# A change to a kernel

A Trainium2 kernel in Tile. Each change is traced through the code before it is run; then its result is given, and at the end why.

## The inputs

From the reference program:

~~~python
D_MODEL = 1024
BATCH = 1
SEQ = 256
DEPTH = 2
MEM_LEN = 256
HEAD_DIM = 64
N_SB_HEADS = 8
N_FOX_HEADS = 8
N_MEM_HEADS = 4
MEM_HEAD_DIM = 128
SB_W = N_SB_HEADS * HEAD_DIM
FOX_W = N_FOX_HEADS * HEAD_DIM
MEM_W = N_MEM_HEADS * MEM_HEAD_DIM
N_BRANCH = 3
IN_W = 3 * SB_W + 3 * FOX_W + N_FOX_HEADS + MEM_W
D_FF = ((8 * D_MODEL // 3 + 127) // 128) * 128
Q_BLOCK = 128
RMS_EPS = 1e-6
N_A_LAYERS = DEPTH // 2
N_B_LAYERS = DEPTH - N_A_LAYERS
CONV_WIDTH = 3
D_FF_2 = 2816
N_HEADS = 8
QK_NOPE_DIM = 128
QK_ROPE_DIM = 64
V_HEAD_DIM = 128
Q_LORA_RANK = 512
KV_LORA_RANK = 256
ROPE_THETA = 10000.0
_drawn_inputs = setup_inputs
def setup_inputs(seed=0):
    out = dict(first_inputs(seed))
    for name, value in second_inputs(seed + 1).items():
        if name != "x":
            out[name + "_2"] = value
    return out
def setup_inputs(seed=0):
    import zlib
    import numpy as np
    out = dict(_drawn_inputs(seed))
    spreads = {}
    factors = {'mem_norm_g': 4.584,
     'b_gate': 5.597,
     'a_mix_norm_2': 3.342,
     'b_mix_norm_2': 8.0,
     'b_q_norm_2': 8.0,
     'kv_in_norm_2': 8.0,
     'kv_norm_2': 8.0,
     'ffn_norm_2': 5.321,
     'final_norm_2': 2.793}
    for name, (base, spread) in spreads.items():
        noise = np.random.default_rng([zlib.crc32(name.encode()), seed]).standard_normal(out[name].shape)
        drawn = base * np.exp(spread * noise) if base else spread * noise
        out[name] = __import__('jax').numpy.asarray(drawn.astype(out[name].dtype))
    for name, factor in factors.items():
        out[name] = (out[name] * factor).astype(out[name].dtype)
    return out
~~~

## The kernel

This version passes the check below. Parts that the changes do not touch are left out, as marked.

~~~python
# ... lines 1 to 5 stand in the diff
from concourse import mybir
F32 = mybir.dt.float32
F32R = mybir.dt.float32r
AF = mybir.ActivationFunctionType
ALU = mybir.AluOpType
AX = mybir.AxisListType
PSUM = bass.MemoryType.PSUM
DRAM = bass.MemoryType.DRAM
P = 128
D = 1024
S = 256
NT = 2
KD = D // P
DFF = 2816
KF = DFF // P
DEPTH = 2
EPS = 1e-6
NEG = -1.0e30
def _by_k(w):
    return w.reshape(w.shape[0] // P, P, w.shape[1])
# ... lines 26 to 48 left out
def _gains(I):
    rows = []
    for l in range(DEPTH):
        rows += [I["ffn1_pre_g"][l], I["ffn1_post_g"][l], I["mix_pre_g"][l], I["mix_post_g"][l],
                 I["ffn2_pre_g"][l], I["ffn2_post_g"][l]]
    rows += [I["mem_norm_g"], I["a_mix_norm_2"][0], I["ffn_norm_2"][0], I["ffn_norm_2"][1], I["final_norm_2"]]
    rows.append(np.concatenate([I["b_q_norm_2"][0], I["kv_norm_2"], np.zeros(256, np.float32)]))
    return np.stack(rows)
# ... lines 57 to 59 left out
def _per_partition(I):
    cols = [I["a_conv_2"][0].reshape(3, 8, P).transpose(2, 1, 0).reshape(P, 24)]
    for l in range(DEPTH):
        cols.append(I["ffn_conv_2"][l].reshape(3, 44, P).transpose(2, 1, 0).reshape(P, 132))
    bf = np.zeros((P, DEPTH), np.float32)
    bf[:8] = I["b_forget"].T
    cols.append(bf)
    cols += [g.reshape(KD, P).T for g in (I["kv_in_norm_2"], I["b_mix_norm_2"][0])]
    return np.ascontiguousarray(np.concatenate(cols, axis=1))
PP_ACONV, PP_FCONV, PP_BF, PP_KV, PP_Q, PP_N = 0, 24, 288, 290, 298, 306
def _consts():
    i = np.arange(P)
    after = (i[:, None] > i[None, :])
# ... lines 73 to 80 left out
C_AFTER, C_ONES, C_STRICT, C_CMASK, C_COS, C_SIN, C_N = 0, 128, 256, 384, 512, 576, 640
class Act:
    def __init__(self, prog, nk):
        n = -(-nk // 4)
        self.hi = [prog.t4(F32R, "acth") for _ in range(n)]
        self.lo = [prog.t4(F32R, "actl") for _ in range(n)]
    def h(self, k, ts=slice(0, S)):
        return self.hi[k // 4][:, k % 4, ts]
    def l(self, k, ts=slice(0, S)):
        return self.lo[k // 4][:, k % 4, ts]
    def part(self, k, n, t):
        ts = slice(t * P, t * P + P)
        return [x[k // 4][:, k % 4:k % 4 + n, ts] for x in (self.hi, self.lo)]
    def blocks(self, k, n):
        return [x[k // 4][:, k % 4:k % 4 + n] for x in (self.hi, self.lo)]
class Task:
    def __init__(self, gen, due):
        self.gen, self.due, self.alive = gen, due, True
class Program:
    NW = 8
    NB4 = 18
    NB2 = 13
    NR = 5
# ... lines 104 to 116 stand in the diff
        self.nc, self.tc, self.stop = nc, tc, stop
        self.sources = {}
        pool = lambda name, **kw: ctx.enter_context(tc.tile_pool(name=name, bufs=1, **kw))
        self.cp, self.wp, self.ap_, self.sp = pool("const"), pool("w"), pool("act"), pool("work")
        self.pm, self.pz, self.pt = [pool(n, space=PSUM) for n in ("pmm", "pz", "ptr")]
        self.dp = pool("dram", space=DRAM)
        self.now, self.tasks, self.inside, self.scales = 0.0, [], False, []
    def spawn(self, gen, delay=0):
        t = Task(gen, self.now + delay)
        self.tasks.append(t)
        self.pump()
        return t
    def step(self, t):
        self.inside = True
        try:
            t.due = max(self.now, t.due) + next(t.gen)
        except StopIteration:
            t.alive = False
            self.tasks.remove(t)
# ... lines 136 to 151 left out
    def join(self, *tasks):
        self.until(lambda: not any(t is not None and t.alive for t in tasks))
    def following(self, task, gen):
        yield from self.wait(task)
        yield from gen
    def wait(self, *tasks):
        while any(t.alive for t in tasks):
            yield 400
# ... lines 160 to 163 left out
    def col(self, n, name):
        return self.sp.tile([P, n], F32, tag="col", bufs=16, name=name)
# ... lines 166 to 176 left out
    def take(self, src, i, parts=1):
        nc, w = self.nc, src.shape[2]
        raw = self.wp.tile([P, 1032], F32, tag="raw", bufs=self.NR, name="raw")
        hi = self.wp.tile([P, 1032], F32R, tag="hi", bufs=self.NW, name="hi")
        lo = self.wp.tile([P, 1032], F32R, tag="lo", bufs=self.NW, name="lo")
        for a in range(0, w, w // parts):
            cs = slice(a, a + w // parts)
            nc.sync.dma_start(out=raw[:, cs], in_=src[i][:, cs])
            self.last_hi = nc.scalar.copy(out=hi[:, cs], in_=raw[:, cs])
            nc.vector.tensor_tensor(out=lo[:, cs], in0=raw[:, cs], in1=hi[:, cs].bitcast(F32), op=ALU.subtract)
        return hi, lo
    def take_gained(self, src, i, gains, w):
        nc = self.nc
        raw = self.wp.tile([P, 1032], F32, tag="raw", bufs=self.NR, name="raw")
        hi = self.wp.tile([P, 1032], F32R, tag="hi", bufs=self.NW, name="hi")
        lo = self.wp.tile([P, 1032], F32R, tag="lo", bufs=self.NW, name="lo")
        n = w * len(gains)
        nc.sync.dma_start(out=raw[:, :n], in_=src[i][:, :n])
        for j, g in enumerate(gains):
            cs = slice(j * w, j * w + w)
            nc.scalar.mul(out=hi[:, cs], in_=raw[:, cs], mul=g)
            nc.vector.scalar_tensor_tensor(out=lo[:, cs], in0=raw[:, cs], scalar=g, in1=hi[:, cs].bitcast(F32),
                                           op0=ALU.mult, op1=ALU.subtract)
        return hi, lo
    def gain(self, name, half=False):
        g = self.sp.tile([P, D], F32, tag="gain", bufs=self.NG, name="gain")
        self.nc.sync.dma_start(out=g, in_=self.gains[GAIN[name]].partition_broadcast(P))
        if half:
            self.nc.gpsimd.tensor_scalar(out=g, in0=g, scalar1=0.5, scalar2=1.0, op0=ALU.mult, op1=ALU.mult)
        return g
    def mm_a(self, outs, x, k, t, hi, lo, first, last):
        nc = self.nc
        ts = slice(t * P, t * P + P)
        for ps, cs in outs:
            nc.tensor.matmul(ps, x.h(k, ts), hi[:, cs], start=first, stop=False)
            nc.tensor.matmul(ps, x.h(k, ts), lo[:, cs], start=False, stop=False)
        for ps, cs in outs:
            nc.tensor.matmul(ps, x.l(k, ts), hi[:, cs], start=False, stop=last)
        self.tick(sum(3 * ps.shape[1] / 2.4 for ps, _ in outs))
    def mm_b(self, ps, x, hi, lo, nk, base=0):
        nc = self.nc
        for k in range(nk):
            c = slice(base + k * P, base + k * P + P)
            nc.tensor.matmul(ps, hi[:, c], x.h(k), start=k == 0, stop=False)
            nc.tensor.matmul(ps, hi[:, c], x.l(k), start=False, stop=False)
            nc.tensor.matmul(ps, lo[:, c], x.h(k), start=False, stop=k == nk - 1)
            self.tick(3 * S / 2.4)
    def cols_b(self, src, blocks, x, nk, per, evac):
        ps = chunk = None
        for b in blocks:
            if b % per == 0:
                chunk = self.take(src, b // per)
            if b % 2 == 0:
                ps = self.mm_bank().rearrange("p (a q) -> p a q", q=S)
            self.mm_b(ps[:, b % 2], x, *chunk, nk, base=(b % per) * nk * P)
            if b % 2:
                evac(b - 1, ps)
    def rows_a(self, chunks, outs, x, done, head=0, tail=0, ready=(None, None)):
        nk = len(chunks)
        held = []
        ready = list(ready)
        def run(t, part):
            self.join(ready[t])
            for k, c in part:
                self.mm_a(outs[t], x, k, t, *c, first=k == 0, last=k == nk - 1)
        for k in range(nk):
            held.append((k, chunks[k]()))
            if k < head:
                run(0, held[-1:])
                if k == min(head, nk) - 1:
                    if head < nk:
                        run(1, held)
                        held = []
            elif k < nk - tail:
# ... lines 251 to 253 left out
        if head >= nk:
# ... lines 255 to 258 left out
        for t in range(NT):
            self.join(ready[t])
# ... lines 261 to 265 left out
    def whole(self, src, nk, per=1, parts=1, gains=None):
        kept = {}
        def one(k):
            if k % per == 0:
                g = gains and [self.pp[:, gains + j:gains + j + 1] for j in range(k, min(k + per, nk))]
# ... lines 271 to 274 left out
    def banks(self, n, w=512):
        ps = [[self.mm_bank(f"acc{t}{a}")[:, :w] for a in range(n)] for t in range(NT)]
        return ps, [[(p, slice(w * a, w * a + w)) for a, p in enumerate(ps[t])] for t in range(NT)]
    def split(self, dst, src, lo_engine=None):
        self.nc.scalar.copy(out=dst[0], in_=src)
        (lo_engine or self.nc.vector).tensor_tensor(out=dst[1], in0=src, in1=dst[0].bitcast(F32), op=ALU.subtract)
    def transposed(self, *parts):
        ps, w = self.tr_bank(), 0
        for n in parts:
            for c in range(n.shape[1] // P):
                self.nc.tensor.transpose(ps[:, w * P:w * P + P], n[:, c * P:c * P + P], self.ident)
                w += 1
        self.tick(w * 107)
        return ps[:, :w * P].rearrange("p (c q) -> p c q", q=P)
    def transpose_split(self, n, dst):
        self.split(dst, self.transposed(n))
    def rstd(self, sums):
        nc = self.nc
        v, r = self.col(1, "v"), self.col(1, "r")
# ... lines 294 to 299 left out
    def mean_sq(self, src, scale):
        junk = self.sp.tile([P, 512], mybir.dt.bfloat16, tag="junk", bufs=1, name="junk")
        ss = self.col(1, "ss")
# ... lines 303 to 308 left out
    def scaled(self, src, r, g):
        n = self.nrm(src.shape[1])
        self.nc.vector.scalar_tensor_tensor(out=n, in0=src, scalar=r, in1=g, op0=ALU.mult, op1=ALU.mult)
        return n
    def gained(self, ps, g):
        n = self.nrm().rearrange("p (c q) -> p c q", q=P)
        self.nc.vector.tensor_tensor(out=n, in0=ps, in1=g.unsqueeze(2).broadcast_to((P, 4, P)), op=ALU.mult)
        return n
    def pre_gain(self, t, g, x, r, delay):
        h = self.h[t]
        ns = []
        for a in range(2):
            cs = slice(a * 512, a * 512 + 512)
            ns.append(self.nrm())
            self.nc.vector.tensor_tensor(out=ns[a], in0=h[:, cs], in1=g[:, cs], op=ALU.mult)
        yield delay
        for a in range(2):
            self.transpose_split(ns[a], x.part(4 * a, 4, t))
        if r is not None:
            self.nc.gpsimd.tensor_copy(out=r[:, t:t + 1], in_=self.row_rstd(h))
    def pre_norm(self, t, g, x, delay, h=None):
        h = self.h[t] if h is None else h
        r = self.row_rstd(h)
        ns = [self.scaled(h[:, a * 512:a * 512 + 512], r, g[:, a * 512:a * 512 + 512]) for a in range(2)]
        yield delay
        for a in range(2):
            self.transpose_split(ns[a], x.part(4 * a, 4, t))
    def residual(self, t, ps, post):
        nc, h = self.nc, self.h[t]
        if post is not None:
            r = self.rstd([self.mean_sq(p, 1.0 / math.sqrt(D)) for p in ps])
        for a in range(2):
            cs = slice(a * 512, a * 512 + 512)
            if post is None:
                nc.vector.tensor_tensor(out=h[:, cs], in0=ps[a], in1=h[:, cs], op=ALU.add)
                continue
            y = self.sp.tile([P, 512], F32, tag="y", bufs=2, name="y")
            nc.vector.scalar_tensor_tensor(out=y, in0=ps[a], scalar=r, in1=post[:, cs], op0=ALU.mult, op1=ALU.mult)
            nc.vector.tensor_tensor(out=h[:, cs], in0=h[:, cs], in1=y, op=ALU.add)
    def row_scales(self):
        return self.sp.tile([P, NT], F32, tag="rows", bufs=2, name="rows")
    def across(self, r, ready):
# ... lines 351 to 357 stand in the diff
                d = self.sp.tile([P, P], F32, tag="diag", bufs=2, name="diag")
                nc.vector.tensor_scalar(out=d, in0=self.ident, scalar1=r[:, t:t + 1], scalar2=None, op0=ALU.mult)
                ds.append(d)
            yield self.DELAY["across"]
            ps = self.tr_bank()
            for t in range(NT):
                nc.tensor.matmul(ps[:, t * P:t * P + P], self.ones32, ds[t], start=True, stop=True)
            nc.vector.tensor_copy(out=rb, in_=ps[:, :S])
        return rb, self.spawn(make())
    def both(self, rb):
        return rb.unsqueeze(1).broadcast_to((P, 2, S))
    def out_proj(self, src, nk, x, post, nxt, tail=None, before={}, head=0, ready=(None, None)):
        ps, outs = self.banks(2)
        tasks = []
        tail = self.TAIL if tail is None else tail
        def then(t):
            self.residual(t, ps[t], post)
            yield from nxt(t)
        chunks = self.whole(src, nk)
        def chunk(k):
            self.join(*before.get(k, ()))
            return chunks[k]()
        self.rows_a([lambda k=k: chunk(k) for k in range(nk)], outs, x, lambda t: tasks.append(self.spawn(then(t))), tail=tail, head=head, ready=ready)
        return tasks
    def ffn(self, name, gw, uw, dw, l, x, r, ready, mid, nxt, early=None):
        nc = self.nc
        cols = lambda I, a, b: [I[gw][l][:, a:b], I[uw][l][:, a:b]]
        head = self.weights(f"{name}_gu0", KD, 1024, lambda I: _side_by_side(cols(I, 0, 512)))
        src = self.weights(f"{name}_gu", 2 * (KF - 4), 1024, lambda I: _woven(cols(I, 512, DFF)))
        dsrc = self.weights(f"{name}_dn", KF, D, lambda I: _by_k(I[dw][l]))
        hT = Act(self, KF)
        ps, outs = self.banks(2)
        def first(t):
# ... lines 391 to 393 left out
            nc.vector.scalar_tensor_tensor(out=a, in0=u, scalar=r[:, t:t + 1], in1=sg, op0=ALU.mult, op1=ALU.mult)
            yield self.DELAY["first"]
            self.transpose_split(a, hT.part(0, 4, t))
        rb, made = self.across(r, ready)
        self.rows_a(self.whole(head, KD, parts=2 if early else 1), outs, x, lambda t: self.spawn(first(t)), head=early or KD, ready=ready)
        rb = self.both(rb)
        self.join(made)
        for c in range(4, KF):
# ... lines 402 to 405 left out
            nc.vector.tensor_tensor(out=gu, in0=bank, in1=rb, op=ALU.mult)
            nc.scalar.activation(out=gu[:, 0], in_=gu[:, 0], func=AF.Silu)
            nc.vector.tensor_tensor(out=gu[:, 0], in0=gu[:, 0], in1=gu[:, 1], op=ALU.mult)
            self.split([d[:, 0] for d in hT.blocks(c, 1)], gu[:, 0])
        return self.out_proj(dsrc, KF, hT, mid(), nxt, head=self.OHEAD)
    def softmax(self, z, nh, nk, scale):
        nc = self.nc
        m, sums = self.col(nh, "m"), self.col(nh, "sums")
        p = self.t2(name="p", shape=(nh, nk))
        nc.vector.tensor_reduce(out=m, in_=z, axis=AX.X, op=ALU.max, negate=True)
        if scale != 1.0:
            nc.vector.tensor_scalar(out=m, in0=m, scalar1=scale, scalar2=None, op0=ALU.mult)
# ... lines 418 to 421 left out
    def weighted(self, kind, p, sums, nh, nk, v, d, dst):
        nc = self.nc
        r = self.col(nh, "rinv")
        nc.vector.reciprocal(out=r, in_=sums)
        nc.vector.tensor_tensor(out=p, in0=p, in1=r.unsqueeze(2).broadcast_to((P, nh, nk)), op=ALU.mult)
        yield self.DELAY[f"{kind}_norm"]
        pT = self.t2(name="pT", shape=(nh, nk // P, P))
        nc.scalar.copy(out=pT.rearrange("p h a q -> p (h a) q"), in_=self.transposed(p.rearrange("p h k -> p (h k)")))
        yield self.DELAY[f"{kind}_pT"]
        ps = self.tr_bank().rearrange("p (c q) -> p c q", q=P)
# ... lines 432 to 436 left out
        self.split(dst, ps[:, :nh // n])
    def keep_before(self, x, engine):
        x = x.rearrange("p (j q) -> p j q", q=P)
        engine.tensor_tensor(out=x, in0=x, in1=self.strict.unsqueeze(1).broadcast_to((P, 4, P)), op=ALU.mult)
    def pair_scores(self, zs, lhs, rhs, n):
        for i in range(n):
            for e in range(2):
                self.nc.tensor.matmul(zs[e][:, i], lhs(slice(64 * e, 64 * e + 64), i), rhs(slice(64 * e, 64 * e + 64), i),
                                      start=True, stop=True)
        self.tick(900)
    def stick_breaking(self, q, k, v, x):
        nc = self.nc
        lbs, hls = {}, {}
        def scores(a, b):
            zs = [self.z_bank() for _ in range(2)]
            self.pair_scores([z.rearrange("p (j q) -> p j q", q=P) for z in zs],
                             lambda rows, j: k[rows, j, a * P:a * P + P], lambda rows, j: q[rows, j, b * P:b * P + P], 4)
            for e, z in enumerate(zs):
# ... lines 455 to 459 left out
                nc.vector.scalar_tensor_tensor(out=lb, in0=z, scalar=0.0, in1=lb, op0=ALU.min, op1=ALU.subtract)
                nc.vector.tensor_tensor(out=z, in0=lb, in1=z, op=ALU.subtract)
                if a == b:
                    self.keep_before(z, nc.vector)
                self.split(hl, z)
# ... lines 465 to 477 left out
        for step, delay in ((lambda: scores(1, 1), "sb_z"), (lambda: scores(0, 1), "sb_ln"), (lambda: sums(1, 1), "sb_cum"),
                            (lambda: sums(0, 1), "sb_next"), (lambda: scores(0, 0), "sb_last"), (lambda: sums(0, 0), "sb_w")):
            step()
            yield self.DELAY[delay]
        for e in range(2):
# ... lines 483 to 491 left out
            self.split(x.blocks(2 * e, 2), ps)
    def decay(self, f, bias, got):
        nc = self.nc
        b8 = self.pp[:8, bias:bias + 1]
# ... lines 496 to 500 left out
        nc.vector.tensor_tensor_scan(out=c, data0=m, data1=sp, initial=0.0, op0=ALU.add, op1=ALU.subtract)
# ... lines 502 to 506 left out
        yield self.DELAY["decay"]
        cq = self.sp.tile([P, NT, 8], F32, tag="cq", bufs=1, name="cq")
        tr = self.tr_bank()
        for t in range(NT):
            nc.tensor.transpose(tr[:, t * 8:t * 8 + 8], c[:, t * P:t * P + P], self.ident[:8, :8])
# ... lines 512 to 514 left out
        for i in range(2):
            nc.gpsimd.tensor_tensor(out=c0[:, 4 * i:4 * i + 4], in0=ck[i][:, :, :P], in1=cm, op=ALU.subtract)
            nc.gpsimd.tensor_tensor(out=ck[i][:, :, P:], in0=ck[i][:, :, P:], in1=cm, op=ALU.subtract)
        got += [cq, ck, c0]
    def forgetting(self, q, k, v, decay, x, before):
        yield from self.wait(*before)
        tasks = []
        for t in range(NT):
            nh, n = 4 // (t + 1), (t + 1) * P
            for j0 in range(0, 4, nh):
                zs = [self.z_bank().rearrange("p (h k) -> p h k", k=n) for _ in range(2)]
                self.pair_scores(zs, lambda rows, i: q[rows, j0 + i, t * P:t * P + P], lambda rows, i: k[rows, j0 + i, :n], nh)
                tasks += [self.spawn(self.forgetting_unit(zs[e], t, e, j0, nh, v, decay, x)) for e in range(2)]
                yield self.DELAY["fox_gap"]
        yield from self.wait(*tasks)
    def forgetting_unit(self, z, t, e, j0, nh, v, decay, x):
# ... lines 531 to 534 left out
        for i in range(nh):
            h = h0 + i
            key = c0[:, h] if t == 0 else ck[h // 4][:, h % 4]
            nc.vector.scalar_tensor_tensor(out=z[:, i], in0=z[:, i], scalar=cq[:, t, h:h + 1], in1=key,
                                           op0=ALU.add, op1=ALU.subtract)
        p, sums = self.softmax(z, nh, n, 1.0)
        yield self.DELAY["fox_p"]
        yield from self.weighted("fox", p, sums, nh, n, lambda a, i: v[:, a, (h0 + i) * 64:(h0 + i) * 64 + 64], 64, x.part(h0 // 2, nh // 2, t))
    def memory_attention(self, q, k, v, x, before):
        yield from self.wait(*before)
        tasks = []
        for t in range(NT):
            for h0 in range(0, 4, 2):
                tasks.append(self.spawn(self.memory_unit(t, h0, q, k, v, x)))
                yield self.DELAY["mem_gap"]
        yield from self.wait(*tasks)
    def memory_unit(self, t, h0, q, k, v, x):
# ... lines 552 to 558 left out
        yield self.DELAY["mem_p"]
        yield from self.weighted("att", p, sums, 2, S, lambda a, i: v[:, a, (h0 + i) * P:(h0 + i) * P + P], P, x.part(h0, 2, t))
    def to_sbuf(self, dst, scale=None):
        def evac(b, ps):
            if scale is None:
                self.nc.vector.tensor_copy(out=dst[:, b:b + 2], in_=ps)
            else:
                self.nc.scalar.mul(out=dst[:, b:b + 2], in_=ps, mul=scale)
        return evac
    def memory_norm(self):
        x, g = Act(self, KD), self.gain("mem")
        def one(t):
            m = self.t4(name="memrow", shape=(D,))
            self.nc.sync.dma_start(out=m, in_=self.mem[t * P:t * P + P, :])
            yield from self.pre_norm(t, g, x, self.DELAY["mem_norm"], h=m)
        tasks = [self.spawn(one(0))]
        return x, tasks + [self.spawn(self.following(tasks[0], one(1)))]
    def memory_kv(self, l, x, ready):
# ... lines 577 to 581 left out
        self.join(*ready)
        self.cols_b(ksrc, range(4), x, KD, 1, self.to_sbuf(k))
        ps, outs = self.banks(1)
        self.rows_a(self.whole(vsrc, KD, 2), outs, x, lambda t: nc.scalar.copy(out=v[:, t], in_=ps[t][0]))
        return k, v
    def spill(self, a):
        d = self.dp.tile(list(a.shape), F32, tag="kv", bufs=2, name="kv")
# ... lines 589 to 594 left out
    def mixer(self, l, x, r, ready, mem, post, nxt):
        nc = self.nc
        part = lambda n: self.weights(f"in_{n}{l}", 4, 1024, lambda I: _by_col(_w_in(I, l)[n]))
# ... lines 598 to 609 left out
        ps = [[self.mm_bank("v"), self.mm_bank("v"), self.z_bank()] for _ in range(NT)]
        outs = [[(p[:, :344], slice(344 * a, 344 * a + 344)) for a, p in enumerate(ps[t])] for t in range(NT)]
        ft = []
        def done(t):
            rt = r[:, t:t + 1]
            nc.scalar.mul(out=vs[:, t, :344], in_=ps[t][0][:, :344], mul=rt)
            nc.scalar.mul(out=vs[:, t, 344:], in_=ps[t][1][:, :168], mul=rt)
            for dst, src in ((vf[:, t, :176], ps[t][1][:, 168:344]), (vf[:, t, 176:], ps[t][2][:, :336]), (fs[:, t], ps[t][2][:, 336:344])):
                nc.vector.tensor_scalar(out=dst, in0=src, scalar1=rt, scalar2=None, op0=ALU.mult)
            if t:
                ft.append(self.spawn(turn()))
        def turn():
            yield self.DELAY["f"]
            tr = self.tr_bank()
            for t in range(NT):
                nc.tensor.transpose(tr[:8, t * P:t * P + P], fs[:, t], self.ident)
# ... lines 626 to 628 left out
            yield from self.decay(f, PP_BF + l, decay)
        decay, self.mem_exps = [], 0
        rb, made = self.across(r, ready)
        self.rows_a(self.whole(src_v, KD), outs, x, done, ready=ready, head=KD)
        self.join(made)
        self.tc.keep_in_program_order(nc.scalar.preload_act_table_set("natural_log_exp_and_others"))
        def proj(n, scale=1.0):
            dst = self.t4(name=n)
            def evac(b, ps):
                nc.vector.scalar_tensor_tensor(out=dst[:, b:b + 2], in0=ps, scalar=scale, in1=self.both(rb), op0=ALU.mult, op1=ALU.mult)
            self.cols_b(part(n), range(4), x, KD, 1, evac)
# ... lines 640 to 642 left out
        tasks = [self.spawn(self.stick_breaking(qs, ks, vs, o[0]))]
        qf, kf = proj("qf", 0.125), proj("kf")
        tasks.append(self.spawn(self.forgetting(qf, kf, vf, decay, o[1], [ft[0], tasks[0]])))
        qm = proj("qm")
        tasks.append(self.spawn(self.memory_attention(qm, mk, mv, o[2], [tasks[1]])))
        halves = [slice(0, 512), slice(512, D)]
        gates = [[self.t4(name="gate", shape=(D,)) for _ in range(NT)] for _ in range(3)]
        for i in range(3):
# ... lines 651 to 653 left out
            def gate(t):
                for a, cs in enumerate(halves):
                    nc.vector.scalar_tensor_tensor(out=gates[i][t][:, cs], in0=ps[t][a], scalar=r[:, t:t + 1], in1=b[:, cs],
                                                   op0=ALU.mult, op1=ALU.add)
            self.rows_a(self.whole(src_g[i], KD), outs, x, gate, head=KD)
        self.until(lambda: self.mem_exps == 4)
        with self.tc.issue_after(self.last_exp.ins):
            for i in range(3):
                for t in range(NT):
                    nc.scalar.activation(out=gates[i][t], in_=gates[i][t], func=AF.Sigmoid)
        merged = Act(self, KD)
        made = []
        def merge(t):
            m = gates[0][t]
            yield self.DELAY["merge"]
            for a, cs in enumerate(halves):
                self.transpose_split(m[:, cs], merged.part(4 * a, 4, t))
        for i in range(3):
            self.join(tasks[i])
            ps, outs = self.banks(2)
            def branch(t):
                for a, cs in enumerate(halves):
                    y = gates[i][t][:, cs]
                    nc.vector.tensor_tensor(out=y, in0=ps[t][a], in1=y, op=ALU.mult)
                    if i:
                        (nc.gpsimd if i == 1 else nc.vector).tensor_tensor(out=gates[0][t][:, cs], in0=gates[0][t][:, cs], in1=y, op=ALU.add)
                if i == 2:
                    made.append(self.spawn(merge(t)))
# ... lines 682 to 688 stand in the diff
                                                op0=ALU.mult, op1=ALU.add)
    def conv3(self, *a):
        self.conv3_last(*a)
        self.conv3_rest(*a)
    def conv_mixer(self, x, r, ready, nxt):
        nc = self.nc
        cols = lambda I, a, b: [I["a_w_in_2"][0][:, D * i + a:D * i + b] for i in (1, 2, 0)]
        head = self.weights("a_in0", KD, 768, lambda I: _side_by_side(cols(I, 0, 256)))
        src = self.weights("a_in", 18, 1024, lambda I: _woven(cols(I, 256, D)))
        dsrc = self.weights("a_out", KD, D, lambda I: _by_k(I["a_w_out_2"][0]))
        y = Act(self, KD)
        ps = [[self.mm_bank("ca"), self.mm_bank("cb")[:, :S]] for _ in range(NT)]
        outs = [[(p[0], slice(0, 512)), (p[1], slice(512, 768))] for p in ps]
        rows = []
        def first(t):
            cc, p, b = [self.t2(name=n)[:, :S] for n in ("cc", "cp", "cb")]
            nc.scalar.mul(out=cc, in_=ps[t][0][:, :S], mul=r[:, t:t + 1])
            nc.vector.scalar_tensor_tensor(out=p, in0=ps[t][0][:, S:], scalar=r[:, t:t + 1], in1=cc, op0=ALU.mult, op1=ALU.mult)
            nc.scalar.mul(out=b, in_=ps[t][1], mul=r[:, t:t + 1])
            rows.append((p, b))
            if t:
                self.spawn(second(), self.DELAY["conv0"])
        def finish(c, p, b):
            z = self.t2(name="cz")[:, :S]
            self.conv3(z, p, PP_ACONV + 3 * c)
            nc.vector.tensor_tensor(out=z, in0=b, in1=z, op=ALU.mult)
            return z
        def second():
            for c in range(2):
                s = slice(c * P, c * P + P)
                ps = self.transposed(*[rows[t][i][:, s] for i in range(2) for t in range(NT)]).rearrange("p (i t) q -> p i (t q)", i=2)
                self.split([d[:, 0] for d in y.blocks(c, 1)], finish(c, ps[:, 0], ps[:, 1]), nc.gpsimd)
                yield self.DELAY["conv_gap"]
        rb, made = self.across(r, ready)
        self.rows_a(self.whole(head, KD), outs, x, first, head=self.HEAD, ready=ready)
        self.join(made)
        for c in range(2, KD):
            bank, bank2 = self.mm_bank("cv"), self.mm_bank("cv")
            parts = [bank[:, :S], bank[:, S:], bank2[:, :S]]
            for i in range(3):
                self.mm_b(parts[i], x, *self.take(src, 3 * (c - 2) + i), KD)
            cc, p = [self.t2(name=n)[:, :S] for n in ("cc", "cp")]
            nc.vector.tensor_tensor(out=cc, in0=parts[0], in1=rb, op=ALU.mult)
            nc.vector.tensor_tensor(out=p, in0=parts[1], in1=cc, op=ALU.mult)
            nc.gpsimd.tensor_tensor(out=p, in0=p, in1=rb, op=ALU.mult)
# ... lines 734 to 740 stand in the diff
        head = self.weights(f"cf_up0{l}", KD, 1024, lambda I: _side_by_side(cols(I, 0, 512)))
        src = self.weights(f"cf_up{l}", 36, 1024, lambda I: _woven(cols(I, 512, DFF)))
        dsrc = self.weights(f"cf_dn{l}", KF, D, lambda I: _by_k(I["ffn_w_down_2"][l]))
# ... lines 744 to 761 stand in the diff
            nc.vector.tensor_copy(out=gu[1], in_=ps[t][1])
            rows.append(gu)
            if t:
                self.spawn(second(), self.DELAY["conv0"])
        def second():
            for c in range(4):
                s = slice(c * P, c * P + P)
                finish(c, self.transposed(*[rows[t][i][:, s] for i in range(2) for t in range(NT)]).rearrange("p (i t) q -> p i (t q)", i=2))
                yield self.DELAY["cf_gap"]
        self.rows_a(self.whole(head, KD), outs, x, first, head=self.HEAD, ready=ready)
        for c in range(4, KF):
            bank = self.mm_bank("cf").rearrange("p (a q) -> p a q", q=S)
            for i in range(2):
                self.mm_b(bank[:, i], x, *self.take(src, 2 * (c - 4) + i), KD)
            finish(c, bank)
        return self.out_proj(dsrc, KF, hT, None, nxt, before=made, head=4)
    def rope(self, src, n, t):
        nc = self.nc
        out = self.t2(name="rope")[:, :n * 64].rearrange("p (n h c) -> p n h c", h=2, c=32)
        tmp = self.t2(name="ropet")[:, :n * 64].rearrange("p (n h c) -> p n h c", h=2, c=32)
        x = src
        cs, sn = [self.cst[:, c + 32 * t:c + 32 * t + 32].unsqueeze(1).broadcast_to((P, n, 32)) for c in (C_COS, C_SIN)]
        for a in range(2):
            nc.vector.tensor_tensor(out=out[:, :, a], in0=x[:, :, a], in1=cs, op=ALU.mult)
            nc.vector.tensor_tensor(out=tmp[:, :, a], in0=x[:, :, 1 - a], in1=sn, op=ALU.mult)
        nc.gpsimd.tensor_tensor(out=out[:, :, 0], in0=out[:, :, 0], in1=tmp[:, :, 0], op=ALU.subtract)
        nc.gpsimd.tensor_tensor(out=out[:, :, 1], in0=out[:, :, 1], in1=tmp[:, :, 1], op=ALU.add)
        return out.rearrange("p n h c -> p (n h c)")
    def latent(self, x, ready, nxt):
# ... lines 791 to 793 left out
        s_uk = self.weights("uk", 2, 1024, lambda I: _pairs(_pairs(_by_col(_head_cols(I["w_ukv_2"], 0, 128, 256, 8)))))
# ... lines 795 to 800 left out
        ckv, cq = Act(self, 2), Act(self, 4)
        kr = self.t2(name="kr")[:, :S]
        def kv(t, ps):
            n = self.scaled(ps[:, :256], norm(ps[:, :256], 256), g[:, 512:768])
            rk = ps[:, 256:320].rearrange("p (h c) -> p h c", h=2).unsqueeze(1).broadcast_to((P, 2, 2, 32))
            two = self.rope(rk, 2, t)
            yield self.DELAY["kv"]
            self.transpose_split(n, ckv.part(0, 2, t))
            nc.vector.tensor_copy(out=kr[:, t * P:t * P + P], in_=self.transposed(two)[:, 0])
        def qlat(t, ps):
            n = self.scaled(ps, norm(ps, 512), g[:, :512])
            yield self.DELAY["q"]
            self.transpose_split(n, cq.part(0, 4, t))
        def rows(x, chunks, t, w):
            ps = self.mm_bank("lat")[:, :w]
            for k, c in enumerate(chunks):
                self.mm_a([(ps, slice(0, w))], x, k, t, *(c() if callable(c) else c), first=k == 0, last=k == len(chunks) - 1)
            return ps
        kept = [[], []]
        def keep(i, c):
            kept[i].append(c())
            return kept[i][-1]
        tkv, tq = [], []
        for t in range(NT):
            self.join(ready[t])
            for i, (src, per, w, g0, then, tasks) in enumerate(((s_dkv, 3, 320, PP_KV, kv, tkv), (s_dq, 2, 512, PP_Q, qlat, tq))):
                chunks = kept[i] if t else [lambda i=i, c=c: keep(i, c) for c in self.whole(src, KD, per, gains=g0)]
                tasks.append(self.spawn(then(t, rows(x, chunks, t, w))))
        qr, tr = self.t4(name="qr"), []
        def qrope(t, ps):
            n = self.rope(ps.rearrange("p (n h c) -> p n h c", h=2, c=32), 8, t)
            yield self.DELAY["rope"]
            nc.scalar.copy(out=qr[:, :, t * P:t * P + P], in_=self.transposed(n))
        self.join(tq[0])
        uqr = [c() for c in self.whole(s_uqr, 4, 2)]
        tr.append(self.spawn(qrope(0, rows(cq, uqr, 0, 512))))
# ... lines 837 to 843 stand in the diff
        self.cols_b(s_uqn, range(4), cq, 4, 2, put(qn, nc.scalar.copy))
        self.join(*tr)
        v = [self.t4(name="mv", shape=(8, P)) for _ in range(NT)]
        x = Act(self, KD)
# ... lines 848 to 853 stand in the diff
        def done_v(t):
            for a in range(2):
                (nc.scalar.copy if a else nc.vector.tensor_copy)(out=v[t].rearrange("p h d -> p (h d)")[:, 512 * a:512 * a + 512], in_=ps3[t][a])
            self.v_done.append(t)
        self.rows_a(self.whole(s_uv, 2), outs3, ckv, done_v)
        return self.latent_out(s_o, x, units, nxt)
    def latent_out(self, src, x, units, nxt):
        ps, outs = self.banks(2)
        chunks, held, tasks, done = self.whole(src, KD), [], [], [0, 0]
        made = lambda e: len(units[e]) == 4 and not any(t.alive for t in units[e])
        def row(t, os=None, k=None):
            if k is None:
                k = done[t]
                done[t] += 1
            if k == len(held):
                held.append(chunks[k]())
            self.mm_a(os or outs[t], x, k, t, *held[k], first=k == 0, last=k == KD - 1)
        def then(t):
            self.residual(t, ps[t], None)
            yield from nxt(t)
        self.until(lambda: made(0))
        for k in range(4):
            row(0)
        while done[1] < 4 and not made(1):
            row(1)
        self.until(lambda: made(1))
        for t in range(NT):
# ... lines 881 to 885 left out
            tasks.append(self.spawn(then(t)))
        return tasks
    def latent_scores(self, units, second, qn, kn, qr, kr, v, x):
        nc = self.nc
        for e, t in ((0, 0), (0, 1), (1, 0), (1, 1)):
# ... lines 891 to 893 left out
            ts = slice(t * P, n)
            zs = [self.z_bank()[:, :2 * n].rearrange("p (h k) -> p h k", k=n) for _ in range(2)]
            for i in range(2):
                for u in range(2):
                    nc.tensor.matmul(zs[u][:, i], qn[e][:, 2 * i + u, ts], kn[e][:, 2 * i + u, :n], start=True, stop=False)
                for u in range(2):
                    rows = slice(64 * u, 64 * u + 64)
                    nc.tensor.matmul(zs[u][:, i], qr[rows, 2 * e + i, ts], kr[rows, :n], start=False, stop=True)
# ... lines 902 to 904 left out
            units[e] += [self.spawn(self.latent_unit(t, e, u, z, v, x)) for u, z in enumerate(zs)]
            yield self.DELAY["lat_gap"]
    def latent_unit(self, t, e, u, z, v, x):
        n = (t + 1) * P
        p, sums = self.softmax(z, 2, n, 192.0 ** -0.5)
        yield self.DELAY["lat_p"]
        while len(self.v_done) < NT:
            yield 400
        ts = slice(t * P, n)
        yield from self.weighted("lat", p, sums, 2, n, lambda a, i: v[a][:, 4 * e + 2 * i + u], P, [y[e][:, u:4:2, ts] for y in (x.hi, x.lo)])
    def run(self, out):
        nc = self.nc
        self.gains = self.dram("gains", (len(GAIN), D), _gains)
        ident = self.dram("ident", (P, P), lambda I: np.eye(P, dtype=np.float32))
        cst = self.dram("consts", (P, C_N), lambda I: _consts())
        ppd = self.dram("pp", (P, PP_N), _per_partition)
        xin = self.dram("x", (S, D), lambda I: I["x"].reshape(S, D))
        self.mem = self.dram("mem", (S, D), lambda I: I["mem"].reshape(S, D))
        self.h = [self.cp.tile([P, D], F32, tag=f"h{t}", name=f"h{t}") for t in range(NT)]
        self.ident = self.cp.tile([P, P], F32, name="ident")
        self.mhalf = self.cp.tile([P, 1], F32, name="mhalf")
        self.ones32 = self.cp.tile([P, P], F32, name="ones32")
        nc.vector.memset(self.mhalf, -0.5)
        nc.vector.memset(self.ones32, 1.0)
        g = self.cp.tile([P, KD], F32, name="g0")
        gd = self.dram("g0", (P, KD), lambda I: I["ffn1_pre_g"][0].reshape(KD, P).T)
        self.cst = self.cp.tile([P, C_N], F32, name="cst")
        self.pp = self.cp.tile([P, PP_N], F32, name="pp")
        self.strict = self.cst[:, C_STRICT:C_STRICT + P]
        self.cmask = self.cst[:, C_CMASK:C_CMASK + P]
        self.tri = self.cp.tile([P, 2 * P], F32R, name="tri")
        self.after, self.ones = self.tri[:, :P], self.tri[:, P:]
        def consts():
            nc.sync.dma_start(out=self.cst, in_=cst)
            nc.sync.dma_start(out=self.pp, in_=ppd)
            nc.scalar.copy(out=self.tri, in_=self.cst[:, C_AFTER:C_AFTER + 2 * P])
# ... lines 941 to 963 stand in the diff
                nc.gpsimd.tensor_copy(out=r[:, t:t + 1], in_=self.row_rstd(self.h[t]))
            yield 0
        def warm(n):
# ... lines 967 to 978 stand in the diff
            if state is None:
                return self.emit(out)
        x2, g2 = Act(self, KD), self.gain("ffnA")
        ready = self.conv_mixer(*state, lambda t: self.pre_norm(t, g2, x2, self.DELAY["n_conv"]))
        if self.stop == "conv":
            return self.emit(out, ready)
        x3 = Act(self, KD)
        def plain(t):
            r = self.row_rstd(self.h[t])
            ns = [self.nrm() for _ in range(2)]
            for a in range(2):
                nc.scalar.mul(out=ns[a], in_=self.h[t][:, a * 512:a * 512 + 512], mul=r)
            yield self.DELAY["n_ffnA"]
            for a in range(2):
                self.transpose_split(ns[a], x3.part(4 * a, 4, t))
        ready = self.conv_ffn(0, x2, ready, plain)
        if self.stop == "ffnA":
            return self.emit(out, ready)
        x4, g4 = Act(self, KD), self.gain("ffnB")
        ready = self.latent(x3, ready, lambda t: self.pre_norm(t, g4, x4, self.DELAY["n_mla"]))
# ... lines 999 to 1001 left out
        def final(t):
            if self.stop != "ffnB":
                r = self.row_rstd(self.h[t])
                for a in range(2):
                    cs = slice(a * 512, a * 512 + 512)
                    nc.sync.dma_start(out=out[t * P:t * P + P, cs], in_=self.scaled(self.h[t][:, cs], r, gf[:, cs]))
            yield 0
        self.join(*self.conv_ffn(1, x4, ready, final))
        if self.stop == "ffnB":
            self.emit(out)
    def layer(self, l, x, r, ready, consts):
        x2, r2 = Act(self, KD), self.row_scales()
        mem, g = [], []
        def mid():
# ... lines 1016 to 1019 left out
            g.append(self.gain(f"mix_pre{l}"))
            return self.gain(f"ffn1_post{l}", half=True)
        ready = self.ffn(f"ffn1_{l}", "ffn1_w_gate", "ffn1_w_up", "ffn1_w_down", l, x, r, ready, mid,
                         lambda t: self.pre_gain(t, g[0], x2, r2, self.DELAY[f"n_ffn1{l}"]), early=None if l else self.HEAD0)
        if self.stop == f"ffn1_{l}":
            return self.join(*ready, *(mem[1] if mem else []))
# ... lines 1026 to 1029 left out
        ready = self.mixer(l, x2, r2, ready, mem, post2, lambda t: self.pre_gain(t, pre2, x3, r3, self.DELAY["n_mix"]))
        if self.stop == f"mix_{l}":
            return self.join(*ready)
        x4, r4 = Act(self, KD), self.row_scales()
        def mid2():
            g.append(self.gain("ffn1_pre1" if l == 0 else "a_mix"))
            return self.gain(f"ffn2_post{l}", half=True)
        ready = self.ffn(f"ffn2_{l}", "ffn2_w_gate", "ffn2_w_up", "ffn2_w_down", l, x3, r3, ready, mid2,
                         lambda t: self.pre_gain(t, g[1], x4, r4, self.DELAY[f"n_ffn2{l}"]))
        if self.stop == f"ffn2_{l}":
            return self.join(*ready)
        return x4, r4, ready
    def emit(self, out, ready=()):
        self.join(*ready)
# ... lines 1044 to 1046 left out
def build(stop=None):
    import concourse.bacc as bacc
    nc = bacc.Bacc("TRN2", target_bir_lowering=False, num_devices=1, dynamic_dma_scratch_size=1024)
    out = nc.dram_tensor("out", (S, D), F32, kind="ExternalOutput").ap()
    with tile.TileContext(nc) as tc, ExitStack() as ctx:
# ... lines 1052 to 1055 left out
def kernel(**inputs):
    from concourse.bass_utils import run_bass_kernel_spmd
    nc, sources = build()
    I = {k: np.asarray(v) for k, v in inputs.items()}
# ... lines 1060 to 1062 left out
~~~

## The check

Each version is built for the chip and then run in the instruction-level simulator with its race detector on. The run must end, and the outputs must be finite and agree with the reference within bounds. A version can fail by a data race, a semaphore race, a deadlock, NaN or inf, wrong values, a read of memory that it has not written, or a refusal by the build. The simulator fills memory that was never written with NaN and refuses most reads of bytes that still belong to an earlier tile. Tile gives a tile its slot at its first write; tiles of one tag take their slots in the order in which the code first writes them, while other ready work may be reordered; a deadlock over slots is found when the kernel is built.

## Change 1, to the kernel above

~~~diff
--- before.py
+++ after.py
@@ -1,5 +1,5 @@
 import math
-from contextlib import ExitStack
+from contextlib import ExitStack, nullcontext
 import numpy as np
 import concourse.bass as bass
 import concourse.tile as tile
@@ -104,13 +104,13 @@
     NG = 3
     FINE = 2
     DELAY = dict(fox_norm=3300, att_norm=3300, lat_norm=3300, f=3000, merge=3000, scale=4500, across=9000, first=4000,
-                 fox_pT=3600, att_pT=3600, lat_pT=3600, sb_z=13000, sb_ln=6000, sb_cum=6000, sb_next=1000, sb_last=13000, sb_w=8000,
+                 fox_pT=3600, att_pT=3600, lat_pT=3600, sb_z=13500, sb_ln=7000, sb_cum=7000, sb_next=1000, sb_last=15000, sb_w=8000,
                  decay=8000, fox_gap=7000, fox_p=13900, mem_gap=3000, mem_p=19500, mem_norm=17000, conv0=2200, conv_gap=3000,
-                 cf_gap=4100, cf_gated=2000, cf_split=9500, kv=5500, q=4000, rope=5600, lat_gap=6000, lat_p=9000, n_conv=9000,
-                 n_ffnA=5500, n_mla=7500, n_ffn10=14900, n_ffn11=8100, n_mix=8300, n_ffn20=8300, n_ffn21=6500)
+                 cf_gap=4100, cf_gated=2000, cf_split=9500, kv=5500, q=4000, rope=5600, lat_gap=6000, lat_p=8000, n_conv=9000,
+                 start=1300, n_ffnA=5500, n_mla=7500, n_ffn10=14900, n_ffn11=8100, n_mix=8300, n_ffn20=8300, n_ffn21=6500)
     TAIL = 8
     HEAD = 8
-    HEAD0 = 1
+    HEAD0 = 3
     OHEAD = 2
     WARM = 2
     def __init__(self, nc, tc, ctx, stop=None):
@@ -351,7 +351,8 @@
         rb = self.sp.tile([P, S], F32, tag="rb", bufs=1, name="rb")
         def make():
             nc = self.nc
-            yield from self.wait(*ready, *self.scales)
+            yield from self.wait(*ready)
+            yield from self.wait(*self.scales)
             self.scales = []
             ds = []
             for t in range(NT):
@@ -682,7 +683,7 @@
             self.rows_a(self.whole(src_br[i], 4), outs, o[i], branch, head=4)
         return self.out_proj(src_out, KD, merged, post, nxt, head=KD, ready=made)
     def conv3_last(self, y, ps, col):
-        self.nc.scalar.mul(out=y, in_=ps, mul=self.pp[:, col + 2:col + 3])
+        self.last_tap = self.nc.scalar.mul(out=y, in_=ps, mul=self.pp[:, col + 2:col + 3])
     def conv3_rest(self, y, ps, col):
         for i in (1, 2):
             self.nc.vector.scalar_tensor_tensor(out=y[:, i:], in0=ps[:, :S - i], scalar=self.pp[:, col + 2 - i:col + 3 - i], in1=y[:, i:],
@@ -734,7 +735,7 @@
             z = finish(c, p, parts[2])
             nc.gpsimd.tensor_tensor(out=z, in0=z, in1=rb, op=ALU.mult)
             self.split([d[:, 0] for d in y.blocks(c, 1)], z, nc.gpsimd)
-        return self.out_proj(dsrc, KD, y, None, nxt)
+        return self.out_proj(dsrc, KD, y, None, nxt, tail=6, head=2)
     def conv_ffn(self, l, x, ready, nxt):
         nc = self.nc
         cols = lambda I, a, b: [I["ffn_w_up_2"][l][:, DFF * i + a:DFF * i + b] for i in range(2)]
@@ -744,18 +745,20 @@
         hT = Act(self, KF)
         ps, outs = self.banks(2)
         rows = []
-        made = {}
+        made, taps = {}, {}
         def finish(c, gu):
             y = self.t2(name="cy", shape=(2, S))
             for part in (self.conv3_last, self.conv3_rest):
                 for i in range(2):
                     part(y[:, i], gu[:, i], PP_FCONV + 132 * l + 3 * (c + KF * i))
+            taps[c] = self.last_tap
             nc.scalar.activation(out=y[:, 0], in_=y[:, 0], func=AF.Silu)
             made[c] = [self.spawn(gated(c, y), self.DELAY["cf_gated"])]
         def gated(c, y):
             nc.gpsimd.tensor_tensor(out=y[:, 0], in0=y[:, 0], in1=y[:, 1], op=ALU.mult)
             yield self.DELAY["cf_split"]
-            self.split([d[:, 0] for d in hT.blocks(c, 1)], y[:, 0], nc.gpsimd)
+            with self.tc.issue_after(taps[c + 1].ins) if c + 1 in taps else nullcontext():
+                self.split([d[:, 0] for d in hT.blocks(c, 1)], y[:, 0], nc.gpsimd)
         def first(t):
             gu = [self.t2(name=n) for n in ("cg", "cu")]
             nc.scalar.copy(out=gu[0], in_=ps[t][0])
@@ -837,7 +840,7 @@
         put = lambda dst, eng: (lambda b, ps: eng(out=dst[b // 4][:, b % 4:b % 4 + 2], in_=ps))
         self.join(*tkv)
         kn = [self.t4(name="kn") for _ in range(2)]
-        self.cols_b(s_uk, range(8), ckv, 2, 4, put(kn, nc.vector.tensor_copy))
+        self.cols_b(s_uk, range(4), ckv, 2, 4, put(kn, nc.vector.tensor_copy))
         self.join(*tq)
         tr.append(self.spawn(qrope(1, rows(cq, uqr, 1, 512))))
         qn = [self.t4(name="qn") for _ in range(2)]
@@ -848,6 +851,7 @@
         self.v_done = []
         units, second = [[], []], []
         scores = self.spawn(self.latent_scores(units, second, qn, kn, qr, kr, v, x))
+        self.cols_b(s_uk, range(4, 8), ckv, 2, 4, put(kn, nc.vector.tensor_copy))
         self.cols_b(s_uqn, range(4, 8), cq, 4, 2, put(qn, nc.scalar.copy))
         second.append(True)
         ps3, outs3 = self.banks(2)
@@ -941,23 +945,9 @@
         x, r = Act(self, KD), self.row_scales()
         def rows(t):
             for a in range(2):
-                cs = slice(a * 512, a * 512 + 512)
-                nc.sync.dma_start(out=self.h[t][:, cs], in_=xin[t * P:t * P + P, cs])
-                if t == a == 0:
-                    nc.sync.dma_start(out=self.ident, in_=ident)
-                    nc.sync.dma_start(out=g, in_=gd)
+                ps = self.transposed(self.h[t][:, a * 512:a * 512 + 512])
+                self.split(x.part(4 * a, 4, t), self.gained(ps, g[:, 4 * a:4 * a + 4]))
             yield 0
-            for a in range(2):
-                ps = self.transposed(self.h[t][:, a * 512:a * 512 + 512])
-                hi, lo = x.part(4 * a, 4, t)
-                if t or a:
-                    self.split((hi, lo), self.gained(ps, g[:, 4 * a:4 * a + 4]), nc.gpsimd)
-                    continue
-                for i in range(4):
-                    gc = g[:, i:i + 1]
-                    nc.scalar.mul(out=hi[:, i], in_=ps[:, i], mul=gc)
-                    nc.vector.scalar_tensor_tensor(out=lo[:, i], in0=ps[:, i], scalar=gc, in1=hi[:, i].bitcast(F32),
-                                                   op0=ALU.mult, op1=ALU.subtract)
             self.scales.append(self.spawn(scale(t), self.DELAY["scale"]))
         def scale(t):
             with self.tc.issue_after(self.last_hi.ins):
@@ -967,12 +957,16 @@
             ps = self.z_bank()
             for _ in range(n):
                 nc.tensor.matmul(ps[:, :P], self.ones32, self.ones32, start=True, stop=True)
+        nc.scalar.dma_start(out=self.ident, in_=ident)
+        nc.scalar.dma_start(out=g, in_=gd)
+        for t, a in ((0, 0), (0, 1), (1, 0), (1, 1)):
+            cs = slice(a * 512, a * 512 + 512)
+            (nc.scalar if t else nc.sync).dma_start(out=self.h[t][:, cs], in_=xin[t * P:t * P + P, cs])
         self.tc.keep_in_program_order(nc.scalar.preload_act_table_set("silu_and_others"))
         ready = [self.spawn(rows(0))]
         self.join(*ready)
         warm(self.WARM)
-        ready.append(self.spawn(rows(1)))
-        self.join(*ready)
+        ready.append(self.spawn(rows(1), self.DELAY["start"]))
         state = (x, r, ready)
         for l in range(DEPTH):
             state = self.layer(l, *state, consts if l == 0 else None)
~~~

### Trace

1. Hunks in diff order.
 - Import: `nullcontext` added.
 - Constants: several `DELAY` values, a new key `start=1300`, `HEAD0` 1 to 3. They alter trace order only.
 - `across`: two waits replace one; touches `self.scales`.
 - `conv3_last`: stores the ACT instruction in `self.last_tap`.
 - `conv_mixer`: `out_proj` gets `tail=6, head=2`; touches tags hi/lo/raw and the four `acc` banks.
 - `conv_ffn`: dict `taps`, and an ordering edge on the ACT half of `split`; touches hT.
 - `latent`: blocks 4..7 of `s_uk` move behind the spawn of `latent_scores`; touches `kn[1]`.
 - `run`, `rows`: input DMAs move out; row splits become uniform. Touches h, ident, g, nrm, x.
 - `run`, tail: DMAs on SP and ACT; rows(1) is spawned with a delay and not joined.

2. Names. `nullcontext` is in contextlib. `self.DELAY["start"]` is in the dict. `self.last_tap` is set by `conv3_last` before `taps[c] = self.last_tap` in the same `finish`. `.ins` is taken on results of `nc.scalar.copy` and `activation` elsewhere; whether `nc.scalar.mul` returns the same kind of object is builder behaviour, but it is another ACT instruction builder. No missing name.

3. `across`. Is scale(1) certain to be in the list when it is waited on? `rows(t)` runs `self.scales.append(...)` after `yield 0`, and only then ends. With rows(1) unjoined, the old form, which unpacked `self.scales` when the generator started, would have seen scale(0) alone. The new form ends `yield from self.wait(*ready)` first, so both rows are dead and both scales are listed before the second call unpacks. The diag instruction reading `r[:, t:t + 1]` is therefore traced after both writers of r. Closed by the split wait.

4. Does `first(t)` of the first ffn read r before scale writes it? That path does not wait for scales. Trace times, counting from the spawn of rows(1) as 0: rows(1) is due at 1300 but runs at the second `mm_a` tick, 2560, and scale(1) is due 4500 after it finishes, with two transposes ticking 428 each, so about 7900. Each `mm_a` ticks 3*512/2.4*2 = 1280. `first(0)` is spawned after at least 8 chunks for t=0 plus those run for t=1. With head 3, that is k=0,1,2 for t=0 (3840), the same for t=1 (7680), then five further chunks. Even 8 chunks for t=0 plus 3 for t=1 is 14080, past 7900. scale(0) is due earlier still. Lines 251 to 265 are left out, but any order that finishes t=0 comes after both scales.

5. `with self.tc.issue_after(self.last_hi.ins)` in scale: does `last_hi` exist? scale(0) is due 4500 after rows(0) ends; `join(rows(0))` does not wait for it. The first `take` comes at k=0 before any matmul tick, so `last_hi` is set by 4500. The new wait loop yields in steps of 400, but only the ticks of matmuls and of the transposes in rows(1) move time before `run(1, ...)`. Fine.

6. `rows_a` with head=3, nk=8, tail=0. k=0: `run(0, held[-1:])` with chunk 0. k=1, 2 likewise; at k=2, `run(1, held)` with chunks 0,1,2 joins `ready[1]`, so rows(1) has traced its x writes before the t=1 matmuls. `first=k == 0` opens each bank once. Three chunks are held against NW=8. Chunks 3..7 take the left-out branch, already entered with HEAD0=1. No slot cycle.

7. Input loads. h[0] halves on SP; ident, g and h[1] on ACT. All are traced before rows(0) reads ident and g, and before rows(1) reads h[1]. The Trainium skill's DMA page says DMAs are not ordered among themselves and that the full semaphore count is the ordering; Tile supplies that wait to each reader, so two issuing engines do no harm. No transposing or casting DMA is involved: F32 to F32.

8. New `rows` body. `gained` takes PSUM `ps` [P,4,128] as its only PSUM input, g [P,4] broadcast, and writes an nrm tile; the Trainium skill's PSUM page allows VectorE one PSUM tensor input. `split` then copies to x hi on ACT and subtracts on VectorE from SBUF operands, shapes [P,4,128] throughout. The removed t=a=0 special case left all of x.part(0,4,0) to `split`: a=0 and a=1 cover k 0..7 for each t. No unwritten x columns.

9. `out_proj(..., tail=6, head=2)`, nk=8. k=0: t=0 chunk 0. k=1: t=0 chunk 1, then t=1 chunks 0,1, held=[]. From k=2, `k < nk - tail` is 2 < 2, false, so k=2..7 are held: six pairs, against eight under TAIL=8. Is the last chunk flagged? `last=k == nk - 1` goes with k=7 for both t. Blocks 0,1 of y come from `second()`, delayed 2200 and 3000; the loop over c=2..7 ticks 6*3*8*320 = 46080 first, so they are traced before chunk 0 is read.

10. `conv_ffn` edge. Can `split(c)` waiting behind `taps[c + 1]` close a cycle? The edge exists only if c+1 is already in `taps`, so its target is earlier in trace order. The target's needs (bank of c+1, a cy slot) were likewise traced earlier. A cy tile lives about 2000+9500 while one c takes 2*8*320 = 5120, so about three are live of NB2=13. For c=21 the key 22 is absent and `nullcontext()` is used. `split` neither yields nor ticks, so no foreign instruction enters the block. The GpSimd half gets no edge, but still reads what the ACT copy wrote under Tile's own dependency. Closed by `if c + 1 in taps`.

11. `latent`. `cols_b(s_uk, range(4), ...)` takes chunk 0; `range(4, 8)` starts with b=4, 4 % 4 == 0, and takes chunk 1. Evacuations at b=4 and 6 write `kn[1][:, 0:2]` and `[:, 2:4]`. Could latent_scores read `kn[1]` unwritten? Its e=1 trips must wait on `second`; lines 891 to 893, where that would stand, are left out. `qn[1]` is already written after the spawn, and `second.append(True)` follows both `cols_b` calls; the list is passed in and no printed line of latent_scores uses it otherwise. The new block adds 4*2*320 = 2560 of trace time. A gate protecting `qn[1]` protects `kn[1]` too.

12. Slots in latent. Units of e=0 keep p until `v_done`: four, plus four of e=1 at most, plus kr: nine of 13. Four-kilobyte tiles: ckv 2, cq 2, qr 1, kn 2, qn 2, v 2, x 4 = 15 of 18 once x3 has been read by the row projections; the later first write of `kn[1]` comes before anything needing its release. z banks are read by softmax when each unit is spawned, so no bank waits on `kn[1]`.

13. Longer `sb_*` and shorter `lat_p` only move trace points. The forgetting task waits on `tasks[0]`, memory on `tasks[1]`, and each branch on `join(tasks[i])`, so readers of o[i] stay behind the writers. Stick-breaking lives about 4500 longer; its sums lines are left out, so slot lifetimes there are not countable, a small residual risk.

14. Weighing. Nothing found fails. The riskiest new accesses are the t=1 rows of x and r, closed by `self.join(ready[t])` and the second wait in `across`; next is `kn[1]`, closed by `second.append(True)` coming after its evacuations. The forecast is a pass, with residual risk in the left-out slot lifetimes.

Verdict before the run: it passes the check (chance of passing: 86 in 100).

### Result

The version passed the check. It also gave the right result on a Trainium2 chip.

## Why change 1 passed

A near version read memory that it had not written, or went out of bounds:

~~~text
RuntimeError: Attempt to read data for sbuf tensor rows_95 (id: 19) accessed memory that's uninitialized
~~~

From that version to this one:

~~~diff
--- before.py
+++ after.py
@@ -352,5 +352,6 @@
         def make():
             nc = self.nc
-            yield from self.wait(*ready, *self.scales)
+            yield from self.wait(*ready)
+            yield from self.wait(*self.scales)
             self.scales = []
             ds = []
~~~

The easiest break was `across` in the first ffn. `rows(1)` is now spawned with `self.DELAY["start"]` and is not joined, so when `make()` starts, `self.scales` holds only scale(0): each `rows(t)` appends its scale task just before it ends. The line `yield from self.wait(*ready)` lets both rows finish first; only then does `yield from self.wait(*self.scales)` unpack the list, with both tasks in it. Both columns of r are therefore written before `scalar1=r[:, t:t + 1]` reads them.

The near version differs only there. Its single `self.wait(*ready, *self.scales)` evaluates the list when the generator first runs. It waits for both rows and scale(0), but not for scale(1), which is due 4500 after `rows(1)` appends it. Its message names the uninitialized SBUF tensor `rows_95`, a `row_scales` tile; the reader is likely the diag `tensor_scalar` for t=1, since the message does not name it.

Tile orders a read only after writes already traced. The deciding rule is in the code: star arguments are unpacked once, at the call. In the earlier kernel the same single wait was safe because `self.join(*ready)` ran after `rows(1)` was spawned, before any layer.

The trace in hindsight. The forecast was right. Step 3 decided it: it named the old unpacking, said it "would have seen scale(0) alone", and closed the doubt on the split wait; the near version's message confirms this. Recounted: 1280 per `mm_a`, 14080 for eleven, 46080, 5120 and 2560 all hold. Steps 4 (what `first` does, the later `rows_a` branches), 5 (how time advances), 11 (the gate on `second`), 12 (which pool counts apply) and 13 (lines of `sums`) rested in part on left-out lines. The pass settles these doubts for this version, and step 2's doubt about `.ins`; the right result on the chip agrees.

To carry over. When a change removes a join and lets a task run later, check every place that unpacks a list this task appends to: the list must be read after the task has appended to it, or a wait misses the late entry.
